# A change to a kernel

A Trainium2 kernel in Tile. Each change is traced through the code before it is run; then its result is given, and at the end why.

## The inputs

From the reference program:

~~~python
D_MODEL = 2048
BATCH = 1
SEQ = 512
DEPTH = 1
HEAD_DIM = 128
D_ATTN = D_MODEL // 2
N_ATTN_HEADS = D_ATTN // HEAD_DIM
D_GMLP = D_MODEL - D_ATTN
N_GMLP_HEADS = D_GMLP // HEAD_DIM
D_MIX = D_ATTN + D_GMLP
CHUNK = 128
Q_BLOCK = 128
D_FF = 4 * D_MODEL
D_IN_PROJ = 3 * D_ATTN + N_ATTN_HEADS + 2 * D_GMLP
EPS = 1e-6
kernel_name = "hymba_fox_gmlp_hybrid_block"
_first_inputs = setup_inputs
_narrow_inputs = setup_inputs
~~~

The reference program's inputs, by name, type and shape:

~~~text
x: float32 [1, 512, 2048]
norm_mix_g: float32 [1, 2048]
w_in: float32 [1, 2048, 5128]
b_f: float32 [1, 8]
gmlp_ln_g: float32 [1, 1024]
gmlp_ln_b: float32 [1, 1024]
w_s: float32 [1, 8, 128, 128]
b_s: float32 [1, 8, 128]
attn_out_g: float32 [1, 1024]
gmlp_out_g: float32 [1, 1024]
w_out: float32 [1, 2048, 2048]
norm_ffn_g: float32 [1, 2048]
w_ff1: float32 [1, 2048, 8192]
w_ff2: float32 [1, 8192, 2048]
norm_final_g: float32 [2048]
~~~

## The kernel

This version passes the check below. Parts that the changes do not touch are left out, as marked.

~~~python
import math
from contextlib import ExitStack
import concourse.bass as bass
from concourse import mybir
from concourse.masks import make_identity
from concourse._compat import with_exitstack
F32 = mybir.dt.float32
F32R = mybir.dt.float32r
BF16 = mybir.dt.bfloat16
AF = mybir.ActivationFunctionType
ALU = mybir.AluOpType
AX = mybir.AxisListType
PE = mybir.EngineType.PE
P = 128
D = 2048
S = 512
NT = S // P
KT = D // P
DA = 1024
H = 8
DFF = 8192
NU = DFF // 512
EPS = 1e-6
GELU_C = math.sqrt(2.0 / math.pi)
GELU_B = 0.044715
MASKED = -1.0e30
G_MIX, G_OUT, G_FFN, B_S, B_F, G_LAST = 0, 16, 32, 48, 56, 57
AHEAD = 3
@with_exitstack
def hybrid_block(ctx, tc, xT, win, wf_in, wout, w1, w2, cols_in, ln_in, ws_in, out):
    nc = tc.nc
    const = ctx.enter_context(tc.tile_pool(name="const", bufs=1))
    sm = ctx.enter_context(tc.tile_pool(name="sm", bufs=4))
    raw_pool = ctx.enter_context(tc.tile_pool(name="raw_pool", bufs=4))
    dram = ctx.enter_context(tc.tile_pool(name="dram", bufs=1, space=bass.MemoryType.DRAM))
    left_stack, right_stack = ExitStack(), ExitStack()
    def pool(name, bufs, side, stack=ctx):
        return stack.enter_context(tc.tile_pool(name=name, bufs=bufs, side=side, reuse_waits="tile"))
    w_pool = pool("w_pool", 4, "left")
# ... lines 40 to 44 left out
    ps_mm = ctx.enter_context(tc.tile_pool(name="ps_mm", bufs=6, space=bass.MemoryType.PSUM))
    ps_ax = ctx.enter_context(tc.tile_pool(name="ps_ax", bufs=1, space=bass.MemoryType.PSUM))
    ctx.enter_context(tc.manual_schedule(engines={PE}))
    def s8(name, dtype=F32, where=None):
        return (where or sr_pool).tile([P, 4, 512], dtype, tag="s8", name=name)
    def t2(name, dtype=F32):
        return t2_pool.tile([P, 512], dtype, tag="t2", name=name)
    def mm(name):
        return ps_mm.tile([P, 512], F32, tag="mm", name=name)
    def ax(name, which=0):
        return ps_ax.tile([P, 512], F32, tag=f"ax{which}", name=name)
    def f(ap):
        return ap.bitcast(F32)
    warm = t2("warm").bitcast(BF16)[:, 0:512]
    nc.vector.memset(warm, 0.0)
    nc.scalar.copy(sm.tile([P, 1], F32, tag="rs", name="act_warm"), warm[:, 0:1])
    ident = const.tile([P, P], F32, name="ident")
    make_identity(nc, ident)
    ones_r = const.tile([P, P], F32R, name="ones_r")
    nc.gpsimd.memset(f(ones_r), 1.0)
    neg_half = const.tile([P, 1], F32, name="neg_half")
    nc.gpsimd.memset(neg_half, -0.5)
    one_col = const.tile([P, 1], F32, name="one_col")
    nc.gpsimd.memset(one_col, 1.0)
    mask = const.tile([P, P], F32, name="mask")
    nc.gpsimd.memset(mask, 0.0)
    nc.gpsimd.affine_select(out=mask, in_=mask, pattern=[[-1, P]], compare_op=ALU.is_ge,
                            fill=MASKED, base=0, channel_multiplier=1)
    cols = const.tile([P, 73], F32, name="cols")
    pwarm = ax("pwarm")
    for _ in range(12):
        nc.tensor.matmul(pwarm, lhsT=warm[:, 0:P], rhs=warm, start=True, stop=True)
    xh4, xl4 = ([s8(f"{n}{c}", F32R, sl_pool) for c in range(4)] for n in ("xh", "xl"))
    xh, xl = ([x4[k // 4][:, k % 4, :] for k in range(KT)] for x4 in (xh4, xl4))
    ss1 = const.tile([P, 512], F32, tag="ssum", name="ss1")
    xr = [s8(f"xr{c}") for c in range(4)]
    nc.scalar.dma_start(out=cols, in_=cols_in)
    def load_x(k, n, eng=None):
        (eng or nc.sync).dma_start(out=xr[k // 4][:, k % 4:k % 4 + n, :], in_=xT[k:k + n].rearrange("k p c -> p k c"))
    def split_x(k):
        t = xr[k // 4][:, k % 4, :]
        nc.scalar.copy(xh[k], t)
        nc.vector.tensor_tensor(xl[k], t, f(xh[k]), ALU.subtract)
    def square_x(k):
        t = xr[k // 4][:, k % 4, :]
        if k == 0:
            nc.scalar.activation(ss1, t, AF.Square)
        else:
            nc.scalar.activation(t, t, AF.Square)
            nc.gpsimd.tensor_tensor(ss1, ss1, t, ALU.add)
    def inv_root(dst, src, n, m, eps=EPS):
        nc.vector.tensor_scalar(dst, src, 1.0 / n, eps, ALU.mult, ALU.add)
        nc.gpsimd.tensor_tensor(dst, dst, neg_half[:, 0:1].broadcast_to([P, m]), ALU.pow)
    def sum_inv_root(r, ss, n, name, bank=None):
        pr = bank or ax(f"pr_{name}", 1)
        for tb in range(NT):
            nc.tensor.matmul(pr[:, tb:tb + 1], lhsT=ss[:, tb * P:(tb + 1) * P], rhs=one_col,
                             start=True, stop=True)
        inv_root(r, pr[:, 0:NT], n, NT)
    def spread_parts(r, name):
        dg, dh, dl = t2(f"dg_{name}"), t2(f"dh_{name}", F32R), t2(f"dl_{name}", F32R)
        for tb in range(NT):
            nc.vector.tensor_scalar(dg[:, tb * P:(tb + 1) * P], ident, r[:, tb:tb + 1], None, ALU.mult)
        nc.scalar.copy(dh, dg)
        nc.vector.tensor_tensor(dl, dg, f(dh), ALU.subtract)
        return dh, dl
    def spread(dst, dh, dl, name):
        pb = ax(f"pb_{name}", 1)
        nc.tensor.matmul(pb, lhsT=ones_r, rhs=dh, start=True, stop=False)
        nc.tensor.matmul(pb, lhsT=ones_r, rhs=dl, start=False, stop=True)
        nc.vector.tensor_copy(dst, pb)
    def mm3(ps, ah, al, bh, bl, start, stop):
        nc.tensor.matmul(ps, lhsT=ah, rhs=bh, start=start, stop=False)
        nc.tensor.matmul(ps, lhsT=ah, rhs=bl, start=False, stop=False)
        nc.tensor.matmul(ps, lhsT=al, rhs=bh, start=False, stop=stop)
    def split_w(raw, gcol, name, pool, tags):
        wh = pool.tile([P, 512], F32R, tag=tags[0], name=f"wh_{name}")
        wl = pool.tile([P, 512], F32R, tag=tags[1], name=f"wl_{name}")
        if gcol is None:
            nc.scalar.copy(wh, raw)
            nc.vector.tensor_tensor(wl, raw, f(wh), ALU.subtract)
        else:
            g = cols[:, gcol:gcol + 1]
            nc.scalar.activation(wh, raw, AF.Copy, scale=g)
            nc.vector.scalar_tensor_tensor(wl, raw, g, f(wh), ALU.mult, ALU.subtract)
        return wh, wl
    def load_pair(src, name, parts=1):
        raw = raw_pool.tile([P, 2, 512], F32, tag="raw", name=f"raw_{name}")
        flat = raw.rearrange("p a b -> p (a b)")
        for i in range(parts):
            c = slice(i * 1024 // parts, (i + 1) * 1024 // parts)
            nc.sync.dma_start(out=flat[:, c], in_=src[:, c])
        return raw
    units = []
    def unit(name, src, piece, nk, gcol, act, feature_major, done, pre=None, split=None, post=None):
        units.append(dict(name=name, src=src, piece=piece, nk=nk, gcol=gcol, act=act,
                          feature_major=feature_major, done=done, pre=pre, split=split,
                          post=post))
    tasks = []
    def start_task(gen, wait=1):
        tasks.append([wait, gen])
    def tick():
        for t in list(tasks):
            t[0] -= 1
            if t[0] <= 0:
                try:
                    t[0] = next(t[1])
                except StopIteration:
                    tasks.remove(t)
    def run_units():
        steps = [(u, k) for u in units for k in range(u["nk"])]
        ready, raws = {}, {}
        def prepare(i):
            u, k = steps[i]
            if u["pre"]:
                u["pre"](k)
            if k % 2 == 0:
                raws[0] = load_pair(u["src"][u["piece"] + k // 2], f"{u['name']}_{k}", 2 if u["pre"] and i == 0 else 1)
            if u["split"]:
                u["split"](k)
            ready[i] = split_w(raws[0][:, k % 2, :], None if u["gcol"] is None else u["gcol"] + k,
                               f"{u['name']}_{k}", w_pool, ("wh", "wl"))
            if u["post"]:
                u["post"](k)
        n = 0
        for i, (u, k) in enumerate(steps):
# ... lines 171 to 173 left out
            if k == 0:
                u["ps"] = [mm(f"ps_{u['name']}_{m}") for m in range(4)]
            wh, wl = ready.pop(i)
            ah, al = u["act"](k)
            for m in range(4):
                c = slice(m * P, (m + 1) * P)
                first, last = k == 0, k == u["nk"] - 1
                if u["feature_major"]:
                    mm3(u["ps"][m], wh[:, c], wl[:, c], ah, al, first, last)
                else:
                    mm3(u["ps"][m], ah[:, c], al[:, c], wh, wl, first, last)
            if k == u["nk"] - 1:
                u["done"](u["ps"])
            tick()
        units.clear()
    def xact(k):
        return xh[k], xl[k]
    r1 = const.tile([P, NT], F32, name="r1")
    rB = const.tile([P, 512], F32, tag="rB", name="rB")
    def norm1_task():
        sum_inv_root(r1, ss1, D, "mix")
        parts = spread_parts(r1, "mix")
        yield 2
        spread(rB, *parts, "mix")
    v_half = {}
    def v_done(half):
        def done(ps):
            vh, vl = s8(f"vh{half}", F32R), s8(f"vl{half}", F32R)
            for tb in range(NT):
                r = r1[:, tb:tb + 1]
                nc.scalar.activation(vh[:, tb, :], ps[tb], AF.Copy, scale=r)
                nc.vector.scalar_tensor_tensor(vl[:, tb, :], ps[tb], r, f(vh[:, tb, :]), ALU.mult, ALU.subtract)
            v_half[half] = (vh, vl)
            if half == 0:
                gates()
        return done
    nFr = const.tile([P, 512], F32R, tag="nF", name="nFr")
    nFq = const.tile([P, NT, H], F32, name="nFq")
    gate = {}
    def gates_load():
        wf = t2("wf")[:, 0:P].rearrange("p (k c) -> p k c", c=H)
        nc.sync.dma_start(out=wf, in_=wf_in)
        gate["wf"], gate["wf2"] = wf, s8("wf2", F32R)
        nc.gpsimd.memset(gate["wf2"].bitcast(F32), 0.0)
        nc.gpsimd.memset(nFr.bitcast(F32), 0.0)
    def gates_prepare():
        wf_g = t2("wf_g")[:, 0:P].rearrange("p (k c) -> p k c", c=H)
        nc.vector.tensor_tensor(wf_g, gate["wf"], cols[:, 0:KT].unsqueeze(2).broadcast_to([P, KT, H]), ALU.mult)
        wf2_v = gate["wf2"].rearrange("p a b -> p (a b)").rearrange("p (k c) -> p k c", c=P)
        nc.scalar.copy(wf2_v[:, :, 0:H], wf_g)
        nc.vector.tensor_tensor(wf2_v[:, :, 32:32 + H], wf_g, f(wf2_v[:, :, 0:H]), ALU.subtract)
        gate["w"] = wf2_v
    def gates():
        pz = ax("pz")
        for k in range(KT):
            nc.tensor.matmul(pz, lhsT=gate["w"][:, k, :], rhs=xh[k], start=(k == 0), stop=False)
            nc.tensor.matmul(pz, lhsT=gate["w"][:, k, :], rhs=xl[k], start=False, stop=(k == KT - 1))
        start_task(gates_task(pz))
# ... lines 232 to 260 left out
        for tb in range(NT):
# ... lines 262 to 265 left out
    rA = const.tile([P, 512], F32, tag="nF", name="rA")
    attn_h, attn_l = [None] * 2, [None] * 2
    def qk_done(u):
        def done(ps):
            qkh, qkl = s8(f"qkh{u}", F32R), s8(f"qkl{u}", F32R)
            for m in range(4):
                t = t2(f"qkt{u}_{m}")
                nc.vector.scalar_tensor_tensor(t, ps[m], 1.0 / math.sqrt(128.0) if m < 2 else 1.0, rB,
                                               ALU.mult, ALU.mult)
                nc.scalar.copy(qkh[:, m, :], t)
                nc.vector.tensor_tensor(qkl[:, m, :], t, f(qkh[:, m, :]), ALU.subtract)
            qk[u] = (qkh, qkl)
            heads.append(2 * u)
            heads.append(2 * u + 1)
        return done
    heads = []
    def attention_task():
        for h in range(H):
            while not heads:
                yield 1
            heads.pop(0)
            start_task(head_task(h), 2)
            yield 8
    def head_task(h):
# ... lines 290 to 292 left out
        sel = sm.tile([P, P], F32R, tag="sel", name=f"sel{h}", bufs=2)
# ... lines 294 to 302 left out
        def scores(qb):
# ... lines 304 to 308 left out
            mx = sm.tile([P, 2], F32, tag="mx", name=f"mx{h}_{qb}")
# ... lines 310 to 318 left out
            rs = sm.tile([P, 1], F32, tag="rs", name=f"rs{h}_{qb}")
# ... lines 320 to 322 left out
        def transposes(qb):
            q = slice(qb * P, (qb + 1) * P)
            pT = ax(f"pT{h}_{qb}", 1)
            for kb in range(qb + 1):
                nc.tensor.transpose(pT[:, kb * P:(kb + 1) * P], p[qb][:, kb * P:(kb + 1) * P], ident)
            pTv = pT.rearrange("p (k c) -> p k c", c=P)[:, 0:qb + 1, :]
            nc.scalar.copy(pth[:, 0:qb + 1, q], pTv)
            nc.vector.tensor_tensor(ptl[:, 0:qb + 1, q], pTv, f(pth[:, 0:qb + 1, q]), ALU.subtract)
# ... lines 331 to 355 left out
        if h == 0:
            attnT["ss"] = const.tile([P, 512], F32, tag="ssum", name="ssa")
            nc.gpsimd.tensor_tensor(attnT["ss"], a, a, ALU.mult)
# ... lines 359 to 361 left out
            nc.gpsimd.tensor_tensor(attnT["ss"], attnT["ss"], sq, ALU.add)
        if h == H - 1:
            yield 3
            r = sm.tile([P, NT], F32, tag="rt", name="rt_attn")
# ... lines 366 to 369 left out
    def attn_split_task():
        for c in range(2):
            attn_h[c], attn_l[c] = (s8(f"{n}{c}", F32R, sl_pool if c else None) for n in ("ah", "al"))
            for j in range(4):
                nc.scalar.copy(attn_h[c][:, j, :], attnT[c][:, j, :])
                nc.vector.tensor_tensor(attn_l[c][:, j, :], attnT[c][:, j, :], f(attn_h[c][:, j, :]), ALU.subtract)
                yield 1
    def gelu_take(ps, dst):
        for tb in range(NT):
            nc.scalar.activation(dst[:, tb, :], ps[tb], AF.Copy, scale=r1[:, tb:tb + 1])
    def gelu_twice(z, name):
        w = t2(f"w{name}")
        nc.scalar.activation(w, z, AF.Square)
        nc.vector.scalar_tensor_tensor(w, w, 1.0 / GELU_B, z, ALU.add, ALU.mult)
        nc.scalar.activation(w, w, AF.Tanh, scale=GELU_C * GELU_B)
        nc.vector.scalar_tensor_tensor(z, w, 1.0, z, ALU.add, ALU.mult)
    gv, gvh, gvl = {}, {}, {}
    bn = const.tile([P, NT, 2, 6], F32, name="bn")
    mv = const.tile([P, NT, 2], F32, name="mv")
    rstd = const.tile([P, NT], F32, name="rstd")
    gate_w = {}
    def spatial_weight(h):
        ws = sm.tile([P, P], F32, tag="sel", name=f"ws{h}", bufs=2)
        wsh = sm.tile([P, P], F32R, tag="wsh", name=f"wsh{h}", bufs=2)
        wsl = sm.tile([P, P], F32R, tag="wsl", name=f"wsl{h}", bufs=2)
        nc.gpsimd.dma_start(out=ws, in_=ws_in[h])
        nc.gpsimd.affine_select(out=ws, in_=ws, pattern=[[1, P]], compare_op=ALU.is_ge,
                                fill=0.0, base=0, channel_multiplier=-1)
        nc.scalar.copy(wsh, ws)
        nc.vector.tensor_tensor(wsl, ws, f(wsh), ALU.subtract)
        gate_w[h] = wsh, wsl
    def zv_done(c):
        def done(ps):
            gv[c] = s8(f"gv{c}")
            gelu_take(ps, gv[c])
            start_task(zv_task(c))
        return done
    def zv_task(c):
# ... lines 408 to 410 left out
        for tb in range(NT):
# ... lines 412 to 417 left out
        for tb in range(NT):
            nc.vector.bn_aggr(mv[:, tb, :], bn[:, tb, :, :].rearrange("p a b -> p (a b)"))
        inv_root(rstd.unsqueeze(2), mv[:, :, 1:2], 1.0, NT, 4.0 * EPS)
        yield 1
        for cc in range(2):
            gvh[cc], gvl[cc] = s8(f"gvh{cc}", F32R), s8(f"gvl{cc}", F32R)
            for tb in range(NT):
                g = gv[cc][:, tb, :]
                nc.vector.scalar_tensor_tensor(g, g, mv[:, tb, 0:1], ln[:, cc, :], ALU.subtract, ALU.mult)
                nc.vector.scalar_tensor_tensor(g, g, rstd[:, tb:tb + 1], ln[:, 2 + cc, :], ALU.mult, ALU.add)
                nc.scalar.copy(gvh[cc][:, tb, :], g)
                nc.vector.tensor_tensor(gvl[cc][:, tb, :], g, f(gvh[cc][:, tb, :]), ALU.subtract)
                yield 1
    ssg = const.tile([P, NT, 2], F32, name="ssg")
    rg = const.tile([P, NT], F32, name="rg")
    rG = const.tile([P, 512], F32, tag="rB", name="rG")
    gm_h, gm_l = [None] * 2, [None] * 2
    def zu_done(c):
        def done(ps):
            u = s8(f"u{c}", F32, sx_pool)
            gelu_take(ps, u)
            start_task(mix_task(c, u))
            if c == 1:
                start_task(load_x4())
        return done
    def mix_task(c, u):
        def mix(j):
            h = 4 * c + j
            hc = slice(j * P, (j + 1) * P)
            pm = ax(f"pm{h}").rearrange("p (t c) -> p t c", c=P)
            wsh, wsl = gate_w[h]
            mm3(pm, wsh, wsl, gvh[c][:, :, hc], gvl[c][:, :, hc], True, True)
            nc.vector.scalar_tensor_tensor(u[:, :, hc], pm, cols[:, B_S + h:B_S + h + 1], u[:, :, hc],
                                           ALU.add, ALU.mult)
        def turn(j):
            if j == 0:
                gm_h[c], gm_l[c] = s8(f"gh{c}", F32R), s8(f"gl{c}", F32R)
            pg = ax(f"pg{c}_{j}", 1 - j % 2)
            for tb in range(NT):
                nc.tensor.transpose(pg[:, tb * P:(tb + 1) * P], u[:, tb, j * P:(j + 1) * P], ident)
            nc.scalar.copy(gm_h[c][:, j, :], pg)
            nc.vector.tensor_tensor(gm_l[c][:, j, :], pg, f(gm_h[c][:, j, :]), ALU.subtract)
        for tb in range(NT):
            gelu_twice(u[:, tb, :], f"zu{c}_{tb}")
            spatial_weight(4 * c + tb) if tb < 2 else None
            yield 1
        yield 2
# ... lines 465 to 480 left out
        for tb in range(NT):
            nc.scalar.activation(t2(f"sqg{c}_{tb}"), u[:, tb, :], AF.Square, accum_out=ssg[:, tb, c:c + 1])
        if c == 1:
            nc.vector.tensor_reduce(rg, ssg, axis=AX.X, op=ALU.add)
            inv_root(rg, rg, DA, NT, 4.0 * EPS)
            parts = spread_parts(rg, "gm")
        yield 1
        turn(3)
        if c == 1:
            yield 4
            spread(rG, *parts, "gm")
    oa = {}
    ffn = {}
    part = {}
    x4 = {}
    def load_x4():
        for c in range(4):
            x4[c] = s8(f"x4_{c}", F32, sl_pool)
            for i in range(2):
                nc.sync.dma_start(out=x4[c][:, 2 * i:2 * i + 2, :],
                                  in_=xT[4 * c + 2 * i:4 * c + 2 * i + 2].rearrange("k p c -> p k c"))
                yield 3
    def a_done(c):
        def done(ps):
            if c != 2:
                oa[c] = s8(f"oa{c}", F32, sx_pool if c < 2 else sl_pool)
            for m in range(4):
                k = 4 * c + m
                o = part[k] = t2(f"part{k}") if c == 2 else oa[c][:, m, :]
                nc.vector.tensor_tensor(o, ps[m], rA, ALU.mult)
                nc.gpsimd.tensor_tensor(o, o, x4[c][:, m, :], ALU.add)
        return done
    def g_done(c):
        def done(ps):
            if c == 3:
                stage["first"] = first_product()
                next(stage["first"])
            if c == 2:
                oa[c] = s8(f"oa{c}")
            for m in range(4):
                k = 4 * c + m
                o, t = oa[c][:, m, :], t2(f"x2_{k}")
                nc.vector.tensor_tensor(t, ps[m], rG, ALU.mult)
                nc.vector.tensor_tensor(o, part[k], t, ALU.add)
                if k == 0:
                    ffn["ss"] = const.tile([P, 512], F32, tag="ssum", name="ssf")
                    nc.scalar.activation(ffn["ss"], o, AF.Square)
                else:
                    nc.scalar.activation(t, o, AF.Square)
                    nc.gpsimd.tensor_tensor(ffn["ss"], ffn["ss"], t, ALU.add)
            start_task(turn_x2(c), 6)
            scale_x2(c)
            if c < 2:
                make_forms(c, range(NF))
            elif c == 2:
                make_forms(c, (A11, A12))
            else:
                make_forms(2, (S1, S2, S3, S4, A22))
                make_forms(3, (A11, A12, S1, S2, S3, S4, A22))
            if c == 3:
                start_task(norm2_task(), 6)
        return done
    r2 = const.tile([P, NT], F32, name="r2")
    x2d = [dram.tile([P, NT, 512], F32, name=f"x2d{c}") for c in range(4)]
    def turn_x2(c):
        for m in range(4):
            xt = t2(f"x2t{c}_{m}")
            pt = mm(f"px{c}_{m}") if c == 3 else ax(f"px{c}_{m}", m % 2)
            for tb in range(NT):
                nc.tensor.transpose(pt[:, tb * P:(tb + 1) * P], oa[c][:, m, tb * P:(tb + 1) * P], ident)
            nc.scalar.copy(xt, pt)
            nc.sync.dma_start(out=x2d[c][:, :, m * P:(m + 1) * P], in_=xt.rearrange("p (t c) -> p t c", c=P))
            yield 2
    def norm2_task():
        r = sm.tile([P, NT], F32, tag="rt", name="rt_ffn")
        sum_inv_root(r, ffn["ss"], D, "ffn", mm("pr_ffn"))
        nc.vector.tensor_tensor(r2, r, r, ALU.mult)
        yield 1
    NF = 7
    A11, A12, A22, S1, S2, S3, S4 = range(NF)
    P1, P2, P3, P4, P5, P6, P7 = range(1, 8)
    left = {P1: A11, P2: A12, P3: S4, P4: A22, P5: S1, P6: S2, P7: S3}
    usual = (P1, P2, P5, P6, P7, P3, P4)
    fac = [dram.tile([NF, P, 1024], F32, name=f"fac{u}") for u in range(NU)]
    stage = {}
    here = tc.keep_in_program_order
    def pairs(t):
        return t.rearrange("p (q c) -> p q c", q=2)
    t1d = [dram.tile([4, P, 512], F32, name=f"t1d{u}") for u in range(NU)]
    t3d = [dram.tile([4, P, 512], F32, name=f"t3d{u}") for u in range(NU)]
    def w1_block(u, j, c, n):
        return w1[8 * u + 2 * j:8 * u + 2 * j + 2][:, :, c:c + n].rearrange("q p c -> p q c")
    def sums_task():
        for u in range(NU):
            for j in range(4):
                b11, b12, b22 = (b_pool.tile([P, 512], F32, tag=f"b{i}", name=f"b{u}{j}{i}") for i in range(3))
                for b, c in ((b12, 256), (b11, 0), (b22, 768)):
                    here(nc.sync.dma_start(out=pairs(b), in_=w1_block(u, j, c, 256)))
                yield 2
                here(nc.vector.tensor_tensor(b11, b11, b12, ALU.add))
                here(nc.vector.tensor_tensor(b22, b22, b12, ALU.add))
                yield 1
                here(nc.sync.dma_start(out=t1d[u][j], in_=b11))
                here(nc.sync.dma_start(out=t3d[u][j], in_=b22))
                yield 2
    forms, x2g = {}, {}
    def scale_x2(c):
        xg, sx = (s8(f"{n}{c}", F32, sx_pool if c > 1 else None) for n in ("xg", "sx"))
        for m in range(4):
            k = 4 * c + m
            nc.scalar.activation(xg[:, m, :], oa[c][:, m, :], AF.Copy, scale=cols[:, G_FFN + k:G_FFN + k + 1])
        xv = xg.rearrange("p (i r) c -> p r i c", r=2)
        a11, a12, a21, a22 = (xv[:, r, :, t:t + 256] for t in (0, 256) for r in range(2))
        s1, s2, s3, s4 = (pairs(sx[:, i, :]) for i in range(4))
        nc.vector.tensor_tensor(s1, a21, a22, ALU.subtract)
        nc.vector.tensor_tensor(s2, s1, a11, ALU.subtract)
        nc.vector.tensor_tensor(s3, a11, a21, ALU.subtract)
        nc.vector.tensor_tensor(s4, a12, s2, ALU.add)
        x2g[c] = [a11, a12, a22, s1, s2, s3, s4]
    def make_forms(c, which):
        for i in which:
            if c % 2 == 0:
                forms[i, c // 2] = (sr_pool if c // 2 else sl_pool).tile([P, 4, 2, 256], F32R, tag="s8", name=f"form{i}_{c}")
            t = forms[i, c // 2][:, 2 * (c % 2):2 * (c % 2) + 2]
            nc.scalar.copy(t[:, :, 0, :], x2g[c][i])
            nc.vector.tensor_tensor(t[:, :, 1, :], x2g[c][i], f(t[:, :, 0, :]), ALU.subtract)
    def first_product():
        groups = [(u, j, p) for u in range(NU) for j in range(4) for p in usual]
        blocks, ready, banks = {}, {}, {}
        def load(u, j):
            if u >= NU:
                return
            b11, t1, t3 = (pairs(t2(f"{n}_{u}{j}")) for n in ("b11", "t1", "t3"))
            r = raw_pool.tile([P, 2, 512], F32, tag="raw", name=f"r{u}{j}")
            nc.sync.dma_start(out=b11, in_=w1_block(u, j, 0, 256))
            nc.sync.dma_start(out=r, in_=w1_block(u, j, 512, 512))
            nc.sync.dma_start(out=t1, in_=pairs(t1d[u][j]))
            nc.sync.dma_start(out=t3, in_=pairs(t3d[u][j]))
            blocks[u, j] = {P1: b11, P2: r[:, :, 0:256], P3: r[:, :, 256:512], P4: t1, P5: t1, P6: t1, P7: t3}
        def prepare(i):
            u, j, p = groups[i]
            b = blocks[u, j]
            if p == P6:
                nc.vector.tensor_tensor(b[P6], b[P6], b[P3], ALU.add)
            if p == P4:
                nc.vector.tensor_tensor(b[P4], b[P4], b[P2], ALU.add)
            wh = w_pool.tile([P, 512], F32R, tag="wh", name=f"fh{u}{j}_{p}")
            wl = w_pool.tile([P, 512], F32R, tag="wl", name=f"fl{u}{j}_{p}")
            nc.scalar.copy(pairs(wh), b[p])
            nc.vector.tensor_tensor(pairs(wl), b[p], pairs(f(wh)), ALU.subtract)
            ready[i] = wh, wl
            if p == P4:
                load(*divmod(4 * u + j + 2, 4))
        sq = {}
        def square(t):
            nc.scalar.activation(t, t, AF.Relu)
            nc.scalar.activation(t, t, AF.Square)
        def evacuate(u, p):
            ps = banks[p]
            if p == P1:
                sq["a"], sq["b"] = s8(f"sqa{u}_", F32, sx_pool), s8(f"sqb{u}_", F32, sx_pool)
            a0, a1, a2, a3 = (sq["a"][:, i, :] for i in range(4))
            b0, b1, b2, b3 = (sq["b"][:, i, :] for i in range(4))
            add = nc.vector.tensor_tensor
            if p == P1:
                nc.scalar.copy(a0, ps)
            elif p == P2:
                add(a1, a0, ps, ALU.add)
                square(a1)
            elif p == P5:
                nc.scalar.copy(a2, ps)
            elif p == P6:
                add(a3, a0, ps, ALU.add)
            elif p == P7:
                add(b0, a3, ps, ALU.add)
                add(b1, a2, b0, ALU.subtract)
                square(b1)
            elif p == P3:
                add(b2, a2, ps, ALU.add)
                add(b2, b2, a3, ALU.subtract)
                square(b2)
            else:
                add(b0, b0, ps, ALU.add)
                square(b0)
                start_task(factors_task(u, [a1, b2, b1, a0, a3, a2, b3], b0))
        load(0, 0)
        load(0, 1)
        for i in range(3):
            prepare(i)
        yield
        n_ready = 3
        for i, (u, j, p) in enumerate(groups):
            while n_ready < len(groups) and n_ready <= i + 3:
                prepare(n_ready)
                n_ready += 1
            if j == 0:
                banks[p] = ax(f"q{u}_{p}", 0 if p == P3 else 1) if p in (P3, P4) else mm(f"q{u}_{p}")
            if i == len(groups) - 1:
                stage["second"] = second_product()
            wh, wl = ready.pop(i)
            a = forms[left[p], j // 2]
            for q in range(2):
                ah, al = a[:, 2 * (j % 2) + q, 0, :], a[:, 2 * (j % 2) + q, 1, :]
                for m in range(2):
                    c = slice(q * 256 + m * P, q * 256 + (m + 1) * P)
                    d = banks[p][:, m * 256:(m + 1) * 256]
                    for w, (l, r) in enumerate(((wh, ah), (wl, ah), (wh, al))):
                        nc.tensor.matmul(d, lhsT=l[:, c], rhs=r, start=j == 0 and q == 0 and m == 0 and w == 0,
                                         stop=j == 3 and q == 1 and w == 2, skip_group_check=True)
            if i == len(groups) - 1:
                next(stage["second"])
            if j == 3:
                evacuate(u, p)
            if i % 2:
                tick()
    def factors_task(u, form, a21):
        a11, a12, a22, s1, s2, s3, s4 = form
        def put(i):
            t = raw_pool.tile([P, 2, 512], F32R, tag="raw", name=f"fc{u}_{i}")
            nc.scalar.copy(t[:, 0, :], form[i])
            nc.vector.tensor_tensor(t[:, 1, :], form[i], f(t[:, 0, :]), ALU.subtract)
            nc.sync.dma_start(out=fac[u][i], in_=f(t).rearrange("p a c -> p (a c)"))
        yield 1
        nc.vector.tensor_tensor(s1, a21, a22, ALU.subtract)
        nc.vector.tensor_tensor(s3, a11, a21, ALU.subtract)
        for i in (A11, A12):
            put(i)
            yield 1
        nc.vector.tensor_tensor(s2, s1, a11, ALU.subtract)
        nc.vector.tensor_tensor(s4, a12, s2, ALU.add)
        for i in (A22, S1, S3, S2, S4):
            put(i)
            yield 1
    def second_product():
        left_stack.close()
        right_stack.close()
        w2_pool = pool("w2_pool", 3, "left")
        f_lo = pool("f_lo", 1, "left")
        raw2a = pool("raw2a", 2, "left")
        acc_pool = pool("acc_pool", 1, "right")
        f_hi = pool("f_hi", 1, "right")
        raw2b = pool("raw2b", 2, "right")
        y_pool = pool("y_pool", 5, "right")
        acc = {(th, q): acc_pool.tile([P, 2, 512], F32, name=f"acc{th}{q}") for th in range(2) for q in range(4)}
        NK = NU // 2
        LAST = NK - 1
        final = (P1, P2, P5, P6, P3, P7, P4)
        units2 = [(kc, n) for kc in range(NK) for n in range(2)]
        def order_of(x):
            return final if units2[x] == (LAST, 1) else usual
        groups = [(x, p, h) for x in range(len(units2)) for p in order_of(x) for h in range(2)]
        raws, facs, ready = {}, {}, {}
        B11, B12, B21, B22 = range(4)
        source = {P1: B11, P2: B21, P3: B22, P4: B21, P5: B11, P6: B11, P7: B12}
        follows = {P6: B11, P7: B12, P3: B22, P4: B21}
        def load(x, b, h):
            if x >= len(units2):
                return
            kc, n = units2[x]
            row, col = divmod(b, 2)
            where = {B21: raw2a, B22: raw2b}.get(b, raw_pool)
            t = where.tile([P, 2, 512], F32, tag="raw", name=f"raw{x}_{b}_{h}")
            raws[x, b, h] = t.rearrange("p a b -> p (a b)")
            nc.sync.dma_start(out=raws[x, b, h], in_=w2[((2 * kc + h) * 4 + 2 * n + col) * 2 + row])
        def load_factor(kc, p):
            if kc >= NK:
                return
            t = (f_hi if p in (P7, P3, P4) else f_lo).tile([P, 2, 1024], F32R, tag=f"fac{p}", name=f"fac{kc}_{p}")
            for h in range(2):
                nc.sync.dma_start(out=f(t)[:, h, :], in_=fac[2 * kc + h][left[p]])
            facs[kc, p] = t
        def prepare(i):
            x, p, h = groups[i]
            def raw(b):
                return raws[x, b, h]
            if p == P5:
                nc.vector.tensor_tensor(raw(B11), raw(B11), raw(B12), ALU.add)
            if p == P6:
                nc.vector.tensor_tensor(raw(B11), raw(B11), raw(B22), ALU.add)
            if p == P7:
                nc.vector.tensor_tensor(raw(B12), raw(B12), raw(B22), ALU.add)
            s = raw(source[p])
            wh = w2_pool.tile([P, 1024], F32R, tag="wh", name=f"wh{x}_{p}_{h}")
            wl = w2_pool.tile([P, 1024], F32R, tag="wl", name=f"wl{x}_{p}_{h}")
            nc.scalar.copy(wh, s)
            nc.vector.tensor_tensor(wl, s, f(wh), ALU.subtract)
            if p == P6:
                nc.vector.tensor_tensor(raw(B21), raw(B21), raw(B11), ALU.add)
            ready[i] = wh, wl
            if p in follows:
                load(x + 1, follows[p], h)
        def take(bank, how):
            for t in range(2):
                how(t, bank[t])
        def add_ps(c, op=ALU.add):
            def how(t, ps):
                nc.vector.tensor_tensor(acc[c][:, t, :], acc[c][:, t, :], ps, op)
            return how
        def keep(name):
            s = [w_pool.tile([P, 512], F32, tag=tag, name=f"{name}_{tag}") for tag in ("wh", "wl")]
            def how(t, ps):
                nc.scalar.copy(s[t], ps)
            return s, how
        def add_kept(c, s, first, bank, ps_op, s_op):
            for t in range(2):
                a = acc[c][:, t, :]
                if not first:
                    nc.vector.tensor_tensor(a, a, bank[t], ps_op)
                    nc.vector.tensor_tensor(a, a, s[t], s_op)
                elif ps_op is ALU.subtract:
                    nc.vector.tensor_tensor(a, s[t], bank[t], ALU.subtract)
                else:
                    nc.vector.tensor_tensor(a, bank[t], s[t], s_op)
        sums = const.tile([P, NT, 4], F32, name="sums")
        rl = const.tile([P, NT], F32, name="rl")
        def load_x2(th, q):
            t = y_pool.tile([P, 2, 512], F32, tag="y", name=f"x2l{th}{q}")
            nc.sync.dma_start(out=t, in_=x2d[q][:, 2 * th:2 * th + 2, :])
            return t
        def settle(th, q, x2l):
            a = acc[th, q]
            for t in range(2):
                tb = 2 * th + t
                nc.vector.scalar_tensor_tensor(a[:, t, :], a[:, t, :], r2[:, tb:tb + 1], x2l[:, t, :],
                                               ALU.mult, ALU.add)
                nc.scalar.activation(x2l[:, t, :], a[:, t, :], AF.Square, accum_out=sums[:, tb, q:q + 1])
        def finish(th):
            tbs = slice(2 * th, 2 * th + 2)
            r = rl[:, tbs]
            nc.vector.tensor_reduce(r, sums[:, tbs, :], axis=AX.X, op=ALU.add)
            inv_root(r, r, D, 2)
            for q in range(4):
                for t in range(2):
                    a, rt = acc[th, q][:, t, :], rl[:, 2 * th + t:2 * th + t + 1]
                    if t:
                        nc.scalar.activation(a, a, AF.Copy, scale=rt)
                    else:
                        nc.vector.tensor_scalar(a, a, rt, None, ALU.mult)
            yield 3
            for q in range(4):
                y = y_pool.tile([P, 4, 256], F32, tag="y", name=f"y{th}{q}")
                for jj in range(2):
                    ps = mm(f"pt{th}{q}{jj}")
                    for j in range(2):
                        for t in range(2):
                            c = 2 * jj + j
                            nc.tensor.transpose(ps[:, j * 256 + t * P:j * 256 + (t + 1) * P],
                                                acc[th, q][:, t, c * P:(c + 1) * P], ident)
                    for j in range(2):
                        k = 4 * q + 2 * jj + j
                        g = cols[:, G_LAST + k:G_LAST + k + 1]
                        d = y[:, 2 * jj + j, :]
                        if j:
                            nc.vector.tensor_scalar(d, ps[:, 256:512], g, None, ALU.mult)
                        else:
                            nc.scalar.activation(d, ps[:, 0:256], AF.Copy, scale=g)
                nc.sync.dma_start(out=out[q * 512:(q + 1) * 512, th * 256:(th + 1) * 256].rearrange("(m p) c -> p m c", p=P),
                                  in_=y)
                if q == 1:
                    yield 1
        banks, kept = {}, {}
        def evacuate(x, p):
            kc, n = units2[x]
            first, end = kc == 0, kc == LAST
            o = order_of(x)
            name = f"{x}_{p}"
            lo, hi = 2 * n, 2 * n + 1
            X, Y, Z = banks["X"], banks.get("Y"), banks.get("Z")
            def done(c):
                if end:
                    settle(*c, x2_for[c])
            if p == P1:
                kept[1], how = keep(f"k1_{x}")
                take(X, how)
                if end:
                    for c in ((0, lo), (0, hi), (1, hi), (1, lo)):
                        x2_for[c] = load_x2(*c)
            elif p == P2:
                add_kept((0, lo), kept[1], first, Y, ALU.add, ALU.add)
                done((0, lo))
            elif p == P6:
                kept[2], how = keep(f"k2_{x}")
                take(X, how)
            elif p == P5:
                kept[5], how = keep(f"k5_{x}")
                take(Z, how)
            elif p == P7:
                add_kept((1, hi), kept[5], first, X, ALU.subtract, ALU.add)
                if o is final:
                    take(X, add_ps((1, lo)))
                done((1, hi))
            elif p == P3:
                add_kept((0, hi), kept[2], first, Z, ALU.add, ALU.subtract)
                done((0, hi))
                if o is final:
                    start_task(finish(0), 1)
            elif p == P4:
                b = banks["W"] if o is final else X
                if first:
                    take(b, lambda t, ps: nc.scalar.copy(acc[1, lo][:, t, :], ps))
                else:
                    take(b, add_ps((1, lo)))
                done((1, lo))
                if o is final:
                    start_task(finish(1), 1)
        x2_for = {}
        for p, b in ((P1, B11), (P2, B21), (P5, B12), (P6, B22)):
            load_factor(0, p)
            for h in range(2):
                load(0, b, h)
        for p in (P7, P3, P4):
            load_factor(0, p)
        for i in range(3):
            prepare(i)
        yield
        n_ready = 3
        for i, (x, p, h) in enumerate(groups):
            while n_ready < len(groups) and n_ready <= i + 2:
                prepare(n_ready)
                n_ready += 1
            kc, n = units2[x]
            chain = {P1: "X", P6: "X", P7: "X", P4: "X", P2: "Y", P5: "Z", P3: "Z"}[p]
            new = p in (P1, P2, P5)
            if p == P4 and order_of(x) is final:
                chain, new = "W", True
            if h == 0 and new:
                banks[chain] = [mm(f"b{chain}{x}_{t}") for t in range(2)]
            wh, wl = ready.pop(i)
            a = facs[kc, p]
            for j in range(2):
                for t in range(2):
                    c = slice(j * 256 + t * P, j * 256 + (t + 1) * P)
                    ah, al = a[:, h, c], a[:, h, 512 + j * 256 + t * P:512 + j * 256 + (t + 1) * P]
                    bh, bl = wh[:, j * 512:(j + 1) * 512], wl[:, j * 512:(j + 1) * 512]
# ... lines 915 to 918 left out
            if h == 1:
                evacuate(x, p)
                if n == 1:
                    load_factor(kc + 1, p)
            tick()
        while tasks:
            tick()
    def first_load(k):
        if k == 0:
            load_x(0, 1)
            load_x(1, 1, nc.scalar)
        elif k % 2 == 0:
            load_x(k, 2)
    def first_post(k):
        square_x(k)
        if k == 4:
            gates_load()
        if k == 12:
            gates_prepare()
        if k == KT - 1:
            start_task(norm1_task(), AHEAD)
    def in_unit(i, name, feature_major, done, *hooks):
        unit(name, win, 8 * i, KT, G_MIX, xact, feature_major, done, *hooks)
# ... lines 942 to 951 left out
    def a_unit(c):
        unit(f"oa{c}", wout, 8 * c, 8, G_OUT,
             lambda k: (attn_h[k // 4][:, k % 4, :], attn_l[k // 4][:, k % 4, :]), True, a_done(c))
    def g_unit(c):
        unit(f"og{c}", wout, 8 * c + 4, 8, G_OUT + 8,
             lambda k: (gm_h[k // 4][:, k % 4, :], gm_l[k // 4][:, k % 4, :]), True, g_done(c))
# ... lines 958 to 963 left out
    run_units()
    for _ in stage["first"]:
        pass
    for _ in stage["second"]:
        pass
def _pieces(np, w):
    k, c = w.shape
    return w.reshape(k // 256, 2, P, c // 512, 512).transpose(3, 0, 2, 1, 4).reshape(-1, P, 1024)
def kernel(**inputs):
# ... lines 973 to 989 left out
    laid = {
        "xT": a["x"][0].T.reshape(KT, P, S),
        "win": _pieces(_np, _np.concatenate(order, axis=1)),
        "wf": w_in[:, 3 * DA:z0].reshape(KT, P, H).transpose(1, 0, 2),
        "wout": _pieces(_np, a["w_out"][0]),
        "w1": _pieces(_np, a["w_ff1"][0]),
        "w2": a["w_ff2"][0].reshape(NU, 2, 2, P, 4, 512).transpose(0, 4, 1, 3, 2, 5).reshape(-1, P, 1024),
        "cols": _np.concatenate([_np.concatenate(columns).reshape(56, P), forget, a["norm_final_g"].reshape(KT, P)]).T,
        "ln": _np.concatenate([a["gmlp_ln_g"][0], a["gmlp_ln_b"][0]]).reshape(1, 4, 512),
# ... lines 999 to 1002 left out
    for name, v in laid.items():
        v = _np.ascontiguousarray(v)
        arrays[f"in_{name}_dram"] = v
        args.append(nc.dram_tensor(f"in_{name}_dram", v.shape, _mybir.dt.from_np(v.dtype), kind="ExternalInput").ap())
    args.append(nc.dram_tensor("out_0_dram", (D, S), F32, kind="ExternalOutput").ap())
# ... lines 1008 to 1012 left out
~~~

## The check

Each version is built for the chip and then run in the instruction-level simulator with its race detector on. The run must end, and the outputs must be finite and agree with the reference within bounds. A version can fail by a data race, a semaphore race, a deadlock, NaN or inf, wrong values, a read of memory that it has not written, or a refusal by the build. The simulator fills memory that was never written with NaN and refuses most reads of bytes that still belong to an earlier tile. Tile gives a tile its slot at its first write; tiles of one tag take their slots in the order in which the code first writes them, while other ready work may be reordered; a deadlock over slots is found when the kernel is built.

## Change 1, to the kernel above

~~~diff
--- before.py
+++ after.py
@@ -95,8 +95,8 @@
     def inv_root(dst, src, n, m, eps=EPS):
         nc.vector.tensor_scalar(dst, src, 1.0 / n, eps, ALU.mult, ALU.add)
         nc.gpsimd.tensor_tensor(dst, dst, neg_half[:, 0:1].broadcast_to([P, m]), ALU.pow)
-    def sum_inv_root(r, ss, n, name, bank=None):
-        pr = bank or ax(f"pr_{name}", 1)
+    def sum_inv_root(r, ss, n, name):
+        pr = ax(f"pr_{name}", 1)
         for tb in range(NT):
             nc.tensor.matmul(pr[:, tb:tb + 1], lhsT=ss[:, tb * P:(tb + 1) * P], rhs=one_col,
                              start=True, stop=True)
@@ -490,7 +490,6 @@
             yield 4
             spread(rG, *parts, "gm")
     oa = {}
-    ffn = {}
     part = {}
     x4 = {}
     def load_x4():
@@ -522,23 +521,15 @@
                 o, t = oa[c][:, m, :], t2(f"x2_{k}")
                 nc.vector.tensor_tensor(t, ps[m], rG, ALU.mult)
                 nc.vector.tensor_tensor(o, part[k], t, ALU.add)
-                if k == 0:
-                    ffn["ss"] = const.tile([P, 512], F32, tag="ssum", name="ssf")
-                    nc.scalar.activation(ffn["ss"], o, AF.Square)
-                else:
-                    nc.scalar.activation(t, o, AF.Square)
-                    nc.gpsimd.tensor_tensor(ffn["ss"], ffn["ss"], t, ALU.add)
             start_task(turn_x2(c), 6)
             scale_x2(c)
             if c < 2:
                 make_forms(c, range(NF))
             elif c == 2:
-                make_forms(c, (A11, A12))
+                make_forms(c, (S1, A11))
             else:
-                make_forms(2, (S1, S2, S3, S4, A22))
-                make_forms(3, (A11, A12, S1, S2, S3, S4, A22))
-            if c == 3:
-                start_task(norm2_task(), 6)
+                make_forms(2, (S2, A12, S3, A22, S4))
+                make_forms(3, (S1, A11, S2, A12, S3, A22, S4))
         return done
     r2 = const.tile([P, NT], F32, name="r2")
     x2d = [dram.tile([P, NT, 512], F32, name=f"x2d{c}") for c in range(4)]
@@ -551,16 +542,12 @@
             nc.scalar.copy(xt, pt)
             nc.sync.dma_start(out=x2d[c][:, :, m * P:(m + 1) * P], in_=xt.rearrange("p (t c) -> p t c", c=P))
             yield 2
-    def norm2_task():
-        r = sm.tile([P, NT], F32, tag="rt", name="rt_ffn")
-        sum_inv_root(r, ffn["ss"], D, "ffn", mm("pr_ffn"))
-        nc.vector.tensor_tensor(r2, r, r, ALU.mult)
-        yield 1
     NF = 7
     A11, A12, A22, S1, S2, S3, S4 = range(NF)
     P1, P2, P3, P4, P5, P6, P7 = range(1, 8)
     left = {P1: A11, P2: A12, P3: S4, P4: A22, P5: S1, P6: S2, P7: S3}
     usual = (P1, P2, P5, P6, P7, P3, P4)
+    first = (P5, P1, P6, P2, P7, P4, P3)
     fac = [dram.tile([NF, P, 1024], F32, name=f"fac{u}") for u in range(NU)]
     stage = {}
     here = tc.keep_in_program_order
@@ -582,7 +569,7 @@
                 yield 1
                 here(nc.sync.dma_start(out=t1d[u][j], in_=b11))
                 here(nc.sync.dma_start(out=t3d[u][j], in_=b22))
-                yield 2
+                yield 1
     forms, x2g = {}, {}
     def scale_x2(c):
         xg, sx = (s8(f"{n}{c}", F32, sx_pool if c > 1 else None) for n in ("xg", "sx"))
@@ -605,7 +592,7 @@
             nc.scalar.copy(t[:, :, 0, :], x2g[c][i])
             nc.vector.tensor_tensor(t[:, :, 1, :], x2g[c][i], f(t[:, :, 0, :]), ALU.subtract)
     def first_product():
-        groups = [(u, j, p) for u in range(NU) for j in range(4) for p in usual]
+        groups = [(u, j, p) for u in range(NU) for j in range(4) for p in first]
         blocks, ready, banks = {}, {}, {}
         def load(u, j):
             if u >= NU:
@@ -620,16 +607,16 @@
         def prepare(i):
             u, j, p = groups[i]
             b = blocks[u, j]
-            if p == P6:
-                nc.vector.tensor_tensor(b[P6], b[P6], b[P3], ALU.add)
-            if p == P4:
-                nc.vector.tensor_tensor(b[P4], b[P4], b[P2], ALU.add)
             wh = w_pool.tile([P, 512], F32R, tag="wh", name=f"fh{u}{j}_{p}")
             wl = w_pool.tile([P, 512], F32R, tag="wl", name=f"fl{u}{j}_{p}")
             nc.scalar.copy(pairs(wh), b[p])
             nc.vector.tensor_tensor(pairs(wl), b[p], pairs(f(wh)), ALU.subtract)
             ready[i] = wh, wl
-            if p == P4:
+            if p == P5:
+                nc.vector.tensor_tensor(b[P6], b[P6], b[P3], ALU.add)
+            if p == P6:
+                nc.vector.tensor_tensor(b[P4], b[P4], b[P2], ALU.add)
+            if p == P3:
                 load(*divmod(4 * u + j + 2, 4))
         sq = {}
         def square(t):
@@ -637,7 +624,7 @@
             nc.scalar.activation(t, t, AF.Square)
         def evacuate(u, p):
             ps = banks[p]
-            if p == P1:
+            if p == P5:
                 sq["a"], sq["b"] = s8(f"sqa{u}_", F32, sx_pool), s8(f"sqb{u}_", F32, sx_pool)
             a0, a1, a2, a3 = (sq["a"][:, i, :] for i in range(4))
             b0, b1, b2, b3 = (sq["b"][:, i, :] for i in range(4))
@@ -659,10 +646,10 @@
                 add(b2, a2, ps, ALU.add)
                 add(b2, b2, a3, ALU.subtract)
                 square(b2)
+                start_task(factors_task(u, [a1, b2, b1, a0, a3, a2, b3], b0))
             else:
                 add(b0, b0, ps, ALU.add)
                 square(b0)
-                start_task(factors_task(u, [a1, b2, b1, a0, a3, a2, b3], b0))
         load(0, 0)
         load(0, 1)
         for i in range(3):
@@ -695,22 +682,20 @@
                 tick()
     def factors_task(u, form, a21):
         a11, a12, a22, s1, s2, s3, s4 = form
-        def put(i):
-            t = raw_pool.tile([P, 2, 512], F32R, tag="raw", name=f"fc{u}_{i}")
-            nc.scalar.copy(t[:, 0, :], form[i])
-            nc.vector.tensor_tensor(t[:, 1, :], form[i], f(t[:, 0, :]), ALU.subtract)
-            nc.sync.dma_start(out=fac[u][i], in_=f(t).rearrange("p a c -> p (a c)"))
         yield 1
         nc.vector.tensor_tensor(s1, a21, a22, ALU.subtract)
         nc.vector.tensor_tensor(s3, a11, a21, ALU.subtract)
-        for i in (A11, A12):
-            put(i)
-            yield 1
         nc.vector.tensor_tensor(s2, s1, a11, ALU.subtract)
         nc.vector.tensor_tensor(s4, a12, s2, ALU.add)
-        for i in (A22, S1, S3, S2, S4):
-            put(i)
-            yield 1
+        for i in range(0, NF, 2):
+            n = min(2, NF - i)
+            yield 2
+            t = raw_pool.tile([P, 2, 512], F32R, tag="raw", name=f"fc{u}_{i}")
+            for k in range(n):
+                nc.scalar.copy(t[:, k, :], form[i + k])
+                nc.vector.tensor_tensor(form[i + k].bitcast(F32R), form[i + k], f(t[:, k, :]), ALU.subtract)
+                nc.sync.dma_start(out=fac[u][i + k][:, 512:1024], in_=form[i + k])
+            nc.sync.dma_start(out=fac[u][i:i + n, :, 0:512].rearrange("i p c -> p i c"), in_=f(t)[:, 0:n, :])
     def second_product():
         left_stack.close()
         right_stack.close()
@@ -797,6 +782,17 @@
             t = y_pool.tile([P, 2, 512], F32, tag="y", name=f"x2l{th}{q}")
             nc.sync.dma_start(out=t, in_=x2d[q][:, 2 * th:2 * th + 2, :])
             return t
+        def second_norm():
+            for th in range(2):
+                for q in range(4):
+                    x2 = load_x2(th, q)
+                    for t in range(2):
+                        tb = 2 * th + t
+                        nc.scalar.activation(x2[:, t, :], x2[:, t, :], AF.Square, accum_out=sums[:, tb, q:q + 1])
+                    yield 3
+            nc.vector.tensor_reduce(r2, sums, axis=AX.X, op=ALU.add)
+            inv_root(r2, r2, D, NT)
+            nc.vector.tensor_tensor(r2, r2, r2, ALU.mult)
         def settle(th, q, x2l):
             a = acc[th, q]
             for t in range(2):
@@ -899,6 +895,8 @@
                 prepare(n_ready)
                 n_ready += 1
             kc, n = units2[x]
+            if (kc, n, p, h) == (NK // 2, 0, P1, 0):
+                start_task(second_norm())
             chain = {P1: "X", P6: "X", P7: "X", P4: "X", P2: "Y", P5: "Z", P3: "Z"}[p]
             new = p in (P1, P2, P5)
             if p == P4 and order_of(x) is final:
~~~

### Trace

**1. Hunks, in order.**
- `sum_inv_root` loses `bank` and always takes tag ax1.
- `ffn` and the sum of squares in `g_done` go, with the "ssum" tile `ssf` and `norm2_task` (one mm bank).
- `make_forms` is called in another order; the counts of 2, 5 and 7 stay.
- The new tuple `first = (P5, P1, P6, P2, P7, P4, P3)` drives `groups` in `first_product`.
- `sums_task` ends each trip with `yield 1` where it had 2.
- `prepare` updates t1 after the P5 and P6 splits; `load` moves to P3.
- `evacuate` allocates sqa/sqb at P5 and starts `factors_task` at P3.
- `factors_task` uses four raw tiles where it had seven, with the low half computed in place in sq.
- `second_norm` (y_pool, `sums`, `r2`) is new and starts at kc=4, n=0, P1, h=0.

**2. t1 in `prepare`.** P4, P5 and P6 share t1. P5 splits b11+b12; `b[P6], b[P6], b[P3]` then adds block P3; P6 splits that; `b[P4], b[P4], b[P2]` follows; P4 splits last. P6 comes after P5 and P4 after P6, and no split of t1 falls between an add and its use. The values equal the former ones. P3 is the last reader of `r`, and `load` for two blocks later stands behind it. This closes.

**3. `evacuate`.** In the new order:
- P5 writes a2, and P1 writes a0.
- P6 writes a3 from a0, and P2 writes a1 from a0.
- P7 writes b0 from a3, then b1 from a2 and b0.
- P4 finishes b0 after b1 has read it.
- P3 reads a2 and a3 into b2, and then the task starts.

Every operand is written before it is read.

**4. `factors_task`.** The indices are A11..S4 = 0..6 and `form` has that order. All four sums are formed before the first in-place subtract, so no later sum reads a residual. The trips are i = 0, 2, 4, 6 with n = 2, 2, 2, 1. The high half goes to columns 0:512 and the low half to 512:1024, both F32 to F32, so a row of 1024 is complete for `load_factor`. Started at group 27, the task writes its tiles at groups 33, 37, 41 and 45; the next sqa is written at 28+21 = 49. For u=15 the four `raw` slots hold B11 and B12 of x=0. B11 is freed after the P6 prepare, which needs no fc tile, so other ready work frees the slot. This closes.

**5. `second_norm`.** x=8 begins at group 112. Loads follow at 112, 115, ..., 133, and the reduction comes at 136. `sums` gets all 4×4 columns before `tensor_reduce`. The first `settle` is in x=14, from group 196, so `r2` is ready. x2d holds tokens on partitions, so each accumulator output covers 512 features and four q make D. The square of the inverse root matches the former `r2`. y_pool has five slots and each x2 tile is read out at once. The later rewrite of `sums` is an ordinary tracked dependency.

**6. `sums_task` and forms.** Each trip becomes 4 ticks where it was 5, so t1d and t3d are written earlier in program order than before. Each form still gets its c=2 half and then its c=3 half before `first_product` reads j=2.

**7. PSUM mm banks.** P5, P1, P6, P2 and P7 hold five of six from u=0, j=0. The sixth serves `px3_0..3` one after another, each released by `nc.scalar.copy(xt, pt)`. Removing `pr_ffn` only relieves this tag.

**8. PSUM ax banks: does the swap of P3 and P4 disturb them?** The line `ax(f"q{u}_{p}", 0 if p == P3 else 1)` is unchanged, so P4 takes ax1 and P3 takes ax0, each with `bufs=1`. P4 opens at group 5 now (formerly group 6); P3 opens at 6 (formerly 5). Each bank is held until its j=3 evacuation: P4 at group 26, P3 at 27. `turn_x2(c)` for c<3 uses `ax(f"px{c}_{m}", m % 2)`.

Its ticks are counted from `start_task(turn_x2(c), 6)` in `g_done(2)`. The tick of that same step (A0) lowers 6 to 5. Trip m=0 runs at A5, m=1 at A7, m=2 at A9, m=3 at A11.

**9. Where A9 and A11 fall.** The unit order stands in left-out lines (958 to 963). If og3 follows og2 directly, its eight steps are A1..A8. `first_product` then ticks at odd groups: i=1 is A9, i=3 is A10, i=5 is A11. So `px2_2` takes ax0 after group 1, and `px2_3` takes ax1 after the matmuls of group 5.

In the old order group 5 was P3 on ax0 and P4 came to ax1 at group 6, so `px2_3` reached ax1 just ahead of it. In the new order group 5 is P4, which already owns ax1.

**10. Consequence under that order.** `px2_3` needs the single ax1 slot of `q0_4`. That slot is freed only after `evacuate(0, P4)`, which needs the P4 matmuls at groups 12, 19 and 26. The tensor engine is under `manual_schedule(engines={PE})`, so the transposes of `px2_3` stand before those matmuls in its order and cannot be passed. The transposes wait for the slot, and the slot waits for matmuls behind them: a cycle.

**11. Is og2 directly before og3?** The printed code leans that way. `part` holds the a-unit result for c=2 until `g_done(2)`, and c=3 alone avoids the ax banks with `mm(f"px{c}_{m}")`. The former P3-on-0, P4-on-1 map also fits the arrival of px2_2 and px2_3 exactly. With an a-unit between them, A11 would come before group 0 and the step would close. The lines are not visible, so this stays conditional.

**12. Weighing.** Arithmetic, factor storage and the late norm all close. A caller of `sum_inv_root` for the attention norm is left out and not judged. The one place that does not close is ax1 at group 5, where P4 now arrives ahead of `px2_3`. If the g units run back to back, the cycle is certain on every schedule and the build finds it. The forecast is a deadlock over the ax1 slot.

Verdict before the run: it deadlocks (chance of passing: 32 in 100).

### Result

The version deadlocked.

~~~text
DeadlockException: Deadlock detected!
Tile px2_3_6525 (needed by I-6526, InstMatmult from kernel.py::541) is waiting for a slot of tag 'ax1' of pool 'ps_ax' (bufs=1); all of that tag's slots are held by q0_4_6511.
Tile fh01_2_6550 (needed by I-6552, InstTensorCopy from kernel.py::612) is waiting for a slot of tag 'wh' of pool 'w_pool' (bufs=4); all of that tag's slots are held by fh00_3_6458, fh01_1_6507, fh01_5_6489, fh01_6_6532.
Tile r11_6908 (needed by I-6910, InstDMACopy from kernel.py::603) is waiting for a slot of tag 'raw' of pool 'raw_pool' (bufs=4); all of that tag's slots are held by r01_6325, r02_6465, r03_6617, r10_6755.
If the tiles on a line above must be live at the same time, raise bufs= for their tag or give some of them another tag.
  line 1006, in kernel: with _tile.TileContext(nc) as tc:
~~~

## Trying a fix

Steps 9 and 10 found it: `px2_3` is the waiting tile of `ax1`, and `q0_4` (`P4 = 4`) is its holder. The `wh` and `raw` lines follow from the stalled matmuls. The bank map must follow the swapped order, so that the later P3 takes `ax1`.

~~~diff
--- before.py
+++ after.py
@@ -662,5 +662,5 @@
                 n_ready += 1
             if j == 0:
-                banks[p] = ax(f"q{u}_{p}", 0 if p == P3 else 1) if p in (P3, P4) else mm(f"q{u}_{p}")
+                banks[p] = ax(f"q{u}_{p}", 0 if p == P4 else 1) if p in (P3, P4) else mm(f"q{u}_{p}")
             if i == len(groups) - 1:
                 stage["second"] = second_product()
~~~

After group 1 `px2_2` uses `ax0` and its copy frees it for P4 at group 5. The tick after group 5 places `px2_3` on `ax1`, ahead of P3 at group 6. The mm count stays at five plus one for `px3`. The remaining risk is a fault hidden behind this one, in the raw slots around the u=15 factors or in the late norm; the counts there look sound. Chance of passing: 82 in 100.

The patched version passed the check.

The run confirms that `ax1` was the only slot fault that stopped the build, and the patched version was not run on a chip. The patch cures the fault: P4 opens `ax0` and P3 opens `ax1`, with the new product order kept. It gives up no part of the change. The transposes of `px2_3` could also take tag mm, whose sixth bank is free at that point by step 7's count.

## Why change 1 failed

A tag with one slot serves its tiles in the order of their first writes, and under `manual_schedule(engines={PE})` the tensor engine keeps the written order. The next tile's transposes can therefore not stand between the matmuls that open the holder and those that must finish before its evacuation.

Before the change, `usual` put P3 before P4 and the bank map gave the later product `ax1`, so the last background transpose came just ahead of it. That timing rests on the left-out unit order.

On a chip. The build stops while the instructions are being ordered, so no program exists and nothing reaches a chip.

The trace in hindsight. The forecast was right. Steps 8 to 10 decided it, and a recount gives the same numbers. Step 9 rested on the left-out unit order, which step 11 inferred and marked conditional; the deadlock agrees with og3 directly following og2. The `wh` holders are the splits for groups 6 to 9, which fits a tensor engine stopped between groups 5 and 6. The failing run left steps 2 to 6 untested; the patched version passed the check with those lines unchanged, though no run tested any of them alone. No second fault showed.

To carry over. When a change moves the point at which a product opens a single-buffered PSUM tag, count the ticks of every background task that still takes that tag. Check that each of its uses stands, on the program-ordered engine, either before the first matmul of the holder or after the last matmul that the holder's evacuation needs.
